# A change to a kernel

A Trainium2 kernel in raw Bass. Each change is traced through the code before it is run; then its result is given, and at the end why.

## The inputs

From the reference program:

~~~python
D_MODEL = 1024
BATCH = 1
SEQ = 256
DEPTH = 2
DEC_BATCH = 1
DEC_SEQ = 64
PAST_LEN = 512
CHUNK = 64
Q_BLOCK = 128
RET_HEADS = 4
RET_DK = D_MODEL // 16
RET_DV = 2 * RET_DK
DIFF_HEADS = 4
DIFF_DH = D_MODEL // 16
DIFF_DV = 2 * DIFF_DH
D_FF = ((8 * D_MODEL // 3 + 255) // 256) * 256
ROPE_THETA = 10000.0
EPS = 1e-6
N_SUB = 3
RET_QK_W = RET_HEADS * RET_DK
RET_V_W = RET_HEADS * RET_DV
DIFF_QK_W = DIFF_HEADS * 2 * DIFF_DH
DIFF_V_W = DIFF_HEADS * DIFF_DV
IN_SIZES = (RET_QK_W, RET_QK_W, RET_V_W, RET_V_W, DIFF_QK_W, DIFF_QK_W, DIFF_V_W)
D_IN = sum(IN_SIZES)
MIX_W = RET_V_W + DIFF_V_W
kernel_name = "hybrid_retention_diffattn_streaming_step"
_drawn_inputs = setup_inputs
def setup_inputs(seed: int = 0) -> dict:
    key = jax.random.key(seed)
    ks = jax.random.split(key, 20)
    f32 = jnp.float32
    nrm = lambda k, shp, s: jax.random.normal(k, shp, f32) * s
    return {
        "x_prompt": nrm(ks[0], (BATCH, SEQ, D_MODEL), 1.0),
        "x_sample": nrm(ks[1], (DEC_BATCH, DEC_SEQ, D_MODEL), 1.0),
        "cache_k": nrm(ks[2], (DEPTH, DEC_BATCH, PAST_LEN, DIFF_HEADS, 2, DIFF_DH), 1.0),
        "cache_v": nrm(ks[3], (DEPTH, DEC_BATCH, PAST_LEN, DIFF_HEADS, DIFF_DV), 1.0),
        "state_ret": nrm(ks[4], (DEPTH, DEC_BATCH, RET_HEADS, RET_DK, RET_DV), 0.5),
        "c_prompt": nrm(ks[5], (BATCH, D_MODEL), 1.0),
        "c_sample": nrm(ks[6], (DEC_BATCH, D_MODEL), 1.0),
        "w_ada": nrm(ks[7], (DEPTH, D_MODEL, N_SUB * 3 * D_MODEL), 0.5 * D_MODEL ** -0.5),
        "b_ada": nrm(ks[8], (DEPTH, N_SUB * 3 * D_MODEL), 0.01),
        "g_norm": 1.0 + nrm(ks[9], (DEPTH, N_SUB, D_MODEL), 0.01),
        "w_ff_up": nrm(ks[10], (DEPTH, 2, D_MODEL, 2 * D_FF), D_MODEL ** -0.5),
        "w_ff_down": nrm(ks[11], (DEPTH, 2, D_FF, D_MODEL), D_FF ** -0.5),
        "w_in": nrm(ks[12], (DEPTH, D_MODEL, D_IN), D_MODEL ** -0.5),
        "w_out": nrm(ks[13], (DEPTH, MIX_W, D_MODEL), MIX_W ** -0.5),
        "g_qk": 1.0 + nrm(ks[14], (DEPTH, 2, DIFF_DH), 0.01),
        "w_lambda": nrm(ks[15], (DEPTH, 4, DIFF_DH), 0.1),
        "g_sub": 1.0 + nrm(ks[16], (DEPTH, DIFF_DV), 0.01),
    }
def setup_inputs(seed=0):
    import zlib
    import numpy as np
    out = dict(_drawn_inputs(seed))
    spreads = {}
    factors = {'g_norm': 4.153, 'g_qk': 5.415, 'w_lambda': 8.0, 'g_sub': 23.549, 'cache_k': 8.0}
    for name, (base, spread) in spreads.items():
        noise = np.random.default_rng([zlib.crc32(name.encode()), seed]).standard_normal(out[name].shape)
        drawn = base * np.exp(spread * noise) if base else spread * noise
        out[name] = __import__('jax').numpy.asarray(drawn.astype(out[name].dtype))
    for name, factor in factors.items():
        out[name] = (out[name] * factor).astype(out[name].dtype)
    return out
~~~

## The kernel

This version passes the check below. Parts that the changes do not touch are left out, as marked.

~~~python
from contextlib import ExitStack
import concourse.bass as bass
from concourse import mybir
import numpy as np
F32 = mybir.dt.float32
F32R = mybir.dt.float32r
ALU = mybir.AluOpType
ACT = mybir.ActivationFunctionType
AX = mybir.AxisListType
P = 128
EPS = 1e-6
CHUNK = 64
PAST = 512
DEPTH = 2
D = 1024
SEQ = 256
DEC = 64
TOK = SEQ + DEC
# ... lines 19 to 22 left out
HEADS = 4
DH = 64
DV = 128
ROWS = [P, P, DEC]
TILE0 = [0, P, SEQ]
# ... lines 28 to 61 left out
MIX_ORDER = [(0, 0), (1, 0), (2, 0), (0, 1), (1, 1), (2, 1)]
MIX_BANK = [0, 1, 4, 2, 3, 5]
T_ID, T_SEL = 0, 128
T_DC, T_DS, T_RC, T_RS = 136, 328, 520, 904
T_MASK, T_RET, T_QDEC, T_KDEC = 1288, 1352, 2376, 2632
T_ALL = 2648
# ... lines 68 to 105 left out
def encoder(nc, x_prompt, x_sample, cache_k, cache_v, state_ret, c_prompt, c_sample, w_ada, b_ada, g_norm,
# ... lines 107 to 122 left out
    decay64 = [float(np.exp(CHUNK * np.log1p(-np.exp2(-5.0 - h)))) for h in range(HEADS)]
    with ExitStack() as ctx:
        def sb(name, shape, dt=F32):
            return ctx.enter_context(nc.sbuf_tensor(name, shape, dt))
        def sem(name):
            return ctx.enter_context(nc.semaphore(name))
# ... lines 129 to 135 left out
        tab = sb("tab", [P, T_ALL])
        ident = tab[:, T_ID:T_ID + P]
# ... lines 138 to 143 left out
        lam_s = sb("lam_s", [P, 8])
        layer_c = sb("layer_c", [P, 4])
        gsub_c = sb("gsub_c", [P, P])
        rope_c = sb("rope_c", [P, 2, 3, 64])
        rope_s = sb("rope_s", [P, 2, 3, 64])
        rstd, std = sb("rstd", [P, TOK]), sb("std", [P, TOK])
        eps_col = sb("eps_col", [P, 1])
        table_probe = sb("table_probe", [P, 1])
        minus_half = sb("minus_half", [P, 8])
        t_buf = sb("t_buf", [P, 2, TOK])
# ... lines 154 to 159 stand in the diff
        after_g = at + 2 * FB * TOK * 4
        ada_raw = [nc.alloc_sbuf_tensor_at(f"ada_raw{s}", [P, 1024], F32, offset=after_g + 4096 * s) for s in range(RING)]
        at_rows = after_g + 4096 * RING
# ... lines 163 to 171 left out
        arena = early = nc.alloc_sbuf_tensor_at("arena", [P, arena_size], F32, offset=at)
# ... lines 173 to 179 left out
        q_nat, k_nat, v_nat = region(3, 512), region(3, 512), region(3, 512)
        rqk_nat, rv_nat, gate_nat = region(3, 512), region(3, 512), region(3, 512)
        mix_at = at + used[0] * 4
        q_t, k_t = region(HEADS, TOK), region(HEADS, TOK)
# ... lines 184 to 186 left out
        cache_t = region(4, PAST)
        probs_at = used[0]
        scratch = region(4, 512)
        region(1, 2 * 2 * (PAST + DEC) - 2048)
        nat_b = region(2, 512)
# ... lines 192 to 194 left out
        state_out = rqk_nat.rearrange("p a b -> p (a b)")[:, 0:1024].rearrange("p (a b) -> p a b", a=2)
        used[0], arena_size = 0, 2 * KB * TOKS
        arena = nc.alloc_sbuf_tensor_at("late", [P, arena_size], F32, offset=h_at)
        cache_val, state_in = region(4, PAST), region(HEADS, DV)
        probs_t, q_dec, k_dec = region(2, 5 * P), region(HEADS, DEC), region(3, 256)
        arena = early
        ps = ctx.enter_context(nc.psum_tensor("ps", [P, 8, 512], F32))
# ... lines 202 to 232 left out
        var_ready = sem("var_ready")
# ... lines 234 to 242 left out
        cache_landed, values_landed = sem("cache_landed"), sem("values_landed")
# ... lines 244 to 248 left out
        copied = sem("copied")
        turned, turn_copied = sem("turned"), sem("turn_copied")
        kdec_ready = sem("kdec_ready")
# ... lines 252 to 257 stand in the diff
        p_turned, p_copied = sem("p_turned"), sem("p_copied")
        diff_done = sem("diff_done")
        diff_sq, diff_out = sem("diff_sq"), sem("diff_out")
        ret_scored, ret_decayed = sem("ret_scored"), sem("ret_decayed")
        ret_done, ret_sq, ret_out = sem("ret_done"), sem("ret_sq"), sem("ret_out")
        state_done, state_copied = sem("state_done"), sem("state_copied")
        mix_turned, mix_hi, mix_lo = sem("mix_turned"), sem("mix_hi"), sem("mix_lo")
        y_turned, y_copied = sem("y_turned"), sem("y_copied")
        block = ctx.enter_context(nc.Block())
        def wait_apart(eng, which, value):
            eng.wait_ge(which, value)
            eng.sem_inc(passed, 1)
# ... lines 270 to 290 left out
        def mod_col(g, sub, kind, kb):
            m = (sub * 3 + kind) * KB
            return mod[:, g, bass.ds(m + kb, 1)] if not isinstance(kb, int) else mod[:, g, m + kb:m + kb + 1]
        def block_of(a, i):
            return a[:, i, :] if isinstance(i, int) else a[:, bass.ds(i, 1), :].rearrange("p a b -> p (a b)")
        def key_tiles(qt):
# ... lines 297 to 313 stand in the diff
                             (c_rows[8:16, :], c_sample.rearrange("b (k p) -> (b k) p", p=P))):
                sp.dma_start(dst, src).then_inc(const_landed, 16)
            for l in range(DEPTH):
                sp.dma_start(param_rows[0:72, l, :], b_ada[l].rearrange("(r p) -> r p", p=P)).then_inc(bias_landed, 16)
                sp.dma_start(param_rows[72:96, l, :], g_norm[l].rearrange("s (k p) -> (s k) p", p=P)).then_inc(bias_landed, 16)
            for t in range(3):
                src = x_prompt[0, t * P:(t + 1) * P, :] if t < 2 else x_sample[0]
                sp.dma_start(x_nat[0:ROWS[t], t, :], src).then_inc(x_landed, 16)
# ... lines 322 to 399 left out
        def _(pe):
# ... lines 401 to 542 left out
            def in_step(l, i, turns, between=None):
# ... lines 544 to 548 left out
                for hf in range(2):
# ... lines 550 to 554 left out
                    for kk in range(2):
# ... lines 556 to 564 left out
                        if cb == 0:
                            pe.wait_ge(hl_ready, l * 3 * KB + KB + k + 1)
# ... lines 567 to 618 stand in the diff
                for h in range(HEADS):
                    if h == HEADS - 1:
                        wait_apart(pe, banks_free, l * STEPS + S_OUT + 2)
                    for j, (o, i0) in enumerate(((0, 0), (256, P))):
                        pe.matmul(ps[:, h, o:o + SEQ - i0], rqk_t[0:DH, HEADS + h, j * P:(j + 1) * P],
                                  rqk_t[0:DH, h, i0:SEQ], start=True, stop=True)
# ... lines 625 to 628 left out
            def retention(l):
# ... lines 630 to 632 left out
                for h in range(HEADS):
                    hv = slice(h * DV, (h + 1) * DV)
# ... lines 635 to 637 left out
                mm.then_inc(ret_done, 1)
                for h in range(HEADS):
                    hv, hd = slice(h * DV, (h + 1) * DV), slice(h * DH, (h + 1) * DH)
# ... lines 641 to 643 left out
                mm.then_inc(state_done, 1)
            def retention_sample(l):
                wait_apart(pe, ret_out, l * 3 + 1)
                sa = att[:, 0, 1536:1792].rearrange("p (h n) -> p h n", h=HEADS)
                for h in range(HEADS):
                    hv = slice(h * DV, (h + 1) * DV)
                    pe.matmul(ps[0:DEC, 0, hv], sa[0:DEC, h, :], rv_nat[0:DEC, 2, hv], start=True, stop=False)
                    mm = pe.matmul(ps[0:DEC, 0, hv], q_dec[0:DH, h, :], state_in[0:DH, h, :], start=False, stop=True)
                mm.then_inc(ret_done, 1)
# ... lines 653 to 661 stand in the diff
                u = s % 2
                half_ready(l, s, 0, hf)
# ... lines 664 to 690 left out
            for l in range(DEPTH):
                ffn(l, 0, S_UP1)
                for i in range(IN):
                    in_step(l, i, [TURN_AT.index((i, hf)) if (i, hf) in TURN_AT else None for hf in range(2)],
# ... lines 695 to 717 stand in the diff
                banks(l, S_OUT + 1, 0)
                wait_apart(pe, mix_lo, l * 6 + 3)
                out_half(l, 0, 0)
                wait_apart(pe, diff_out, l * 3 + 3)
# ... lines 722 to 740 left out
        def _(act):
# ... lines 742 to 744 left out
            for t in range(3):
                act.wait_ge(x_turned, t + 1)
                for half in range(2):
                    last = act.activation(x[:, 4 * half:4 * half + 4, TILE0[t]:TILE0[t] + ROWS[t]],
                                          ps[:, 2 * t + half, :].rearrange("p (b r) -> p b r", b=4)[:, :, 0:ROWS[t]],
                                          ACT.Copy)
                last.then_inc(x_copied, 1)
            act.wait_ge(x_copied, 3)
            def split(l, s, j=0):
# ... lines 754 to 757 left out
                for hf in range(2):
                    act.activation(w_hi[s % 2][:, hf * w:(hf + 1) * w], raw[s % 2][:, hf * w:(hf + 1) * w],
                                   ACT.Copy).then_inc(hi_ready, 1)
            def square(count, kb, u):
                act.activation(t_buf[:, u, :], block_of(x, kb), ACT.Square).then_inc(sq_ready, 1)
            def copy_rows(group):
# ... lines 764 to 766 left out
                act.activation(ada_rows[:], ps[:, 4 + group % 2, 0:256], ACT.Copy).then_inc(rows_copied, 1)
# ... lines 768 to 820 left out
            def ffn(l, f, s0):
# ... lines 822 to 827 left out
                if f == 0:
                    act.wait_ge(lam_sums, l + 1)
                    act.activation(lam_s[:, 2:4], lam_s[:, 0:2], ACT.Exp).then_inc(lam_exp, 1)
# ... lines 831 to 840 left out
            def copy_turned(l, n, dst):
                act.wait_ge(turned, l * 16 + n + 1)
                parts, blocks, rows = dst.shape
                act.activation(dst, ps[0:parts, 6 + n % 2, 0:blocks * P].rearrange("p (b r) -> p b r", b=blocks)
                               [:, :, 0:rows], ACT.Copy).then_inc(turn_copied, 1)
            for l in range(DEPTH):
# ... lines 847 to 854 left out
                for i in range(IN):
# ... lines 856 to 867 left out
                    for t in range(3):
                        src = ps[0:ROWS[t], b + t, :]
                        if kind in (DQ, DK):
                            c = cb * 3 + t
                            if c >= 2:
                                act.wait_ge(var_ready, l * 12 + c - 1)
                            act.activation(nat_b[0:ROWS[t], c % 2, :], src, ACT.Square).then_inc(nat_sq, 1)
                        elif kind != RQK:
                            dst = {DVAL: v_nat, RV: rv_nat, RG: gate_nat}[kind]
# ... lines 877 to 941 stand in the diff
                    act.wait_ge(mix_turned, l * 6 + m + 1)
                    act.activation(mix_hi_b[:, 4 * half:4 * half + 4, TILE0[t]:TILE0[t] + ROWS[t]],
                                   ps[:, MIX_BANK[m], :].rearrange("p (b r) -> p b r", b=4)[:, :, 0:ROWS[t]],
                                   ACT.Copy).then_inc(mix_hi, 1)
                for i in range(OUT):
                    if i < OUT - 1:
                        split(l, S_OUT + i + 2)
                    for m in (2 * i, 2 * i + 1):
                        n = (l * 3 + 1) * KB + m
                        scale_head(l * 3 + 2, m)
                        act.wait_ge(sq_used, KB + n - 1)
                        act.activation(t_buf[:, m % 2, :], x[:, m, :], ACT.Square).then_inc(sq_ready, 1)
# ... lines 954 to 956 left out
            for t in range(3):
                act.wait_ge(y_turned, t + 1)
                act.activation(x_nat[0:ROWS[t], t, :], ps[0:ROWS[t], 2 * t:2 * t + 2, :].rearrange("p a b -> p (a b)"),
                               ACT.Copy).then_inc(y_copied, 1)
        @block.vector
        def _(dve):
# ... lines 963 to 971 left out
            def split(l, s, j=0):
                nn = l * (STEPS // 2) + s // 2 + j
                w = half_cols(s)
                for hf in range(2):
                    dve.wait_ge(hi_ready, 4 * nn + 2 * (s % 2) + hf + 1)
                    cols = slice(hf * w, (hf + 1) * w - hf * pool_cols(s))
                    dve.tensor_tensor(w_lo[s % 2][:, cols], raw[s % 2][:, cols], w_hi[s % 2][:, cols], ALU.subtract)\
                        .then_inc(lo_ready, 1)
            def take(group):
# ... lines 981 to 984 left out
                dve.tensor_tensor(mod[:, :, m].rearrange("p g (j c) -> p g c j", c=2),
                                  ps[:, 7, 0:16].rearrange("p (c g j) -> p g c j", c=2, g=2),
                                  bias_t[:, layer, m].rearrange("p (j c) -> p c j", c=2).unsqueeze(1)
                                  .to_broadcast([P, 2, 2, 4]), ALU.add).then_inc(mod_taken, 1)
                dve.drain()
                if what == 1:
                    gain = gain_t[:, layer, sub * KB:(sub + 1) * KB].unsqueeze(1).to_broadcast([P, 2, KB])
                    dve.tensor_tensor(mod[:, :, m], mod[:, :, m], gain, ALU.mult)
                    dve.drain()
                elif what == 2 and sub != 1:
                    dve.tensor_scalar(mod[:, :, m], mod[:, :, m], 0.5, None, ALU.mult)
                    dve.drain()
# ... lines 997 to 1111 left out
            def add_eps(sums, width):
                dve.tensor_scalar(sums, sums, width * EPS, None, ALU.add).then_inc(var_ready, 1)
# ... lines 1114 to 1142 left out
            for l in range(DEPTH):
# ... lines 1144 to 1151 left out
                for i in range(IN):
# ... lines 1153 to 1162 left out
                    if kind in (DQ, DK):
# ... lines 1164 to 1169 left out
                        for t in range(3):
# ... lines 1171 to 1178 left out
                            if t < 2:
                                dve.drain()
                            else:
                                dve.drain().then_inc(banks_free, 1)
# ... lines 1183 to 1189 left out
                    elif kind == RQK:
                        for t in range(3):
                            rows = ROWS[t]
                            src = ps[0:rows, b + t, :].rearrange("p (q n w) -> p q n w", q=2, n=HEADS)
# ... lines 1194 to 1201 left out
                            dve.tensor_tensor(rqk_nat[0:rows, t, :], rqk_nat[0:rows, t, :], nat_a[0:rows, t % 2, :],
                                              ALU.add).then_inc(nat_ready, 1)
                            dve.drain()
                    else:
                        wait_apart(dve, copied, l * 9 + {DVAL: 3, RG: 6, RV: 9}[kind])
                    if kind not in (DQ, DK):
                        dve.drain().then_inc(banks_free, 1)
                dve.wait_ge(state_landed, 16 * l + 16)
                for t in range(3):
                    rows = ROWS[t]
                    kd = tab[0:rows, T_KDEC + 4 * t:T_KDEC + 4 * t + 4].unsqueeze(2).to_broadcast([rows, HEADS, DH])
                    last = dve.tensor_tensor(k_dec[0:rows, t, :].rearrange("p (n w) -> p n w", n=HEADS),
                                             rqk_nat[0:rows, t, 256:512].rearrange("p (n w) -> p n w", n=HEADS),
                                             kd, ALU.mult)
                last.then_inc(kdec_ready, 1)
                dve.wait_ge(ret_scored, l + 1)
                pa = att[:, 0, 0:1536].rearrange("p (h n) -> p h n", h=HEADS)
                rd = tab[:, T_RET:T_RET + 1024].rearrange("p (h n) -> p h n", h=HEADS)
                dve.tensor_tensor(pa[:, :, 0:SEQ], ps[:, 0:4, 0:SEQ], rd, ALU.mult)
                dve.tensor_tensor(pa[:, :, SEQ:SEQ + P], ps[:, 0:4, SEQ:SEQ + P], rd[:, :, 0:P], ALU.mult)
                dve.tensor_tensor(att[0:DEC, 0, 1536:1792].rearrange("p (h n) -> p h n", h=HEADS),
                                  ps[0:DEC, 6, 0:4 * DEC].rearrange("p (h n) -> p h n", h=HEADS),
                                  rd[0:DEC, :, 0:DEC], ALU.mult)
# ... lines 1225 to 1233 stand in the diff
                    power_back(l * 12 + 7 + t, sums, DV ** 0.5)
                    for h in range(HEADS):
                        hv = slice(h * DV, (h + 1) * DV)
                        last = dve.scalar_tensor_tensor(gate_nat[0:rows, t, hv], ps[0:rows, RET_BANK[t], hv],
                                                        sums[:, h:h + 1], gate_nat[0:rows, t, hv],
# ... lines 1239 to 1326 stand in the diff
                        diff_scale(2)
                    dve.wait_ge(mix_hi, l * 6 + m + 1)
                    tok = slice(TILE0[t], TILE0[t] + ROWS[t])
                    dve.tensor_tensor(mix_lo_b[:, 4 * half:4 * half + 4, tok],
                                      ps[:, MIX_BANK[m], :].rearrange("p (b r) -> p b r", b=4)[:, :, 0:ROWS[t]],
                                      mix_hi_b[:, 4 * half:4 * half + 4, tok], ALU.subtract).then_inc(mix_lo, 1)
                for i in range(OUT):
                    s = S_OUT + i
                    dve.wait_ge(step_done, l * STEPS + s + 3)
                    for m in range(2):
                        update(l, s, 0, 2 * (s % 2) + m, 1, 2 * i + m, 0)
                    dve.drain().then_inc(banks_free, 1)
# ... lines 1339 to 1348 left out
        def _(pool):
# ... lines 1350 to 1353 left out
            def split(l, s, j=0):
# ... lines 1355 to 1357 left out
                cols = slice(2 * w - pool_cols(s), 2 * w)
# ... lines 1359 to 1364 left out
            def add_squares(n, kb):
# ... lines 1366 to 1368 left out
                pool.drain()
# ... lines 1370 to 1386 left out
            def power(l, n, cols, rows):
                pool.wait_ge(var_ready, l * 12 + n + 1)
                v = small[0:rows, cols]
                pool.tensor_tensor(v, v, minus_half[0:rows, 0:cols.stop - cols.start], ALU.pow).then_inc(pow_ready, 1)
            def store(dst, src, done):
                pool.dma_start(dst, src).then_inc(done, 16)
            for l in range(DEPTH):
# ... lines 1394 to 1410 left out
                for t in range(3):
                    kd, vd = (kp_d, vp_d) if t < 2 else (ks_d, vs_d)
                    r = slice(t * P, (t + 1) * P) if t < 2 else slice(0, DEC)
                    store(kd[l, r, :], k_nat[0:ROWS[t], t, :], out_landed)
                    store(vd[l, r, :], v_nat[0:ROWS[t], t, :], out_landed)
                for n in range(6):
                    if n == 3:
# ... lines 1418 to 1424 stand in the diff
                ffn(l, 1, S_UP2)
            for t in range(3):
                pool.wait_ge(y_copied, t + 1)
# ... lines 1428 to 1445 left out
    for i, shape in enumerate(_OUTS):
# ... lines 1447 to 1450 left out
~~~

## The check

Each version is built for the chip and then run in the instruction-level simulator with its race detector on. The run must end, and the outputs must be finite and agree with the reference within bounds. A version can fail by a data race, a semaphore race, a deadlock, NaN or inf, wrong values, a read of memory that it has not written, or a refusal by the build. The simulator fills memory that was never written with NaN and refuses most reads of bytes that still belong to an earlier tile.

## Change 1, to the kernel above

~~~diff
--- before.py
+++ after.py
@@ -154,6 +154,8 @@
         f_buf = sb("f_buf", [P, 2, TOK])
         small = sb("small", [P, 64])
         shift_w = sb("shift_w", [P, 2, 2, 2])
+        unit_s = sb("unit_s", [P, 2, 40])
+        unit_e = sb("unit_e", [P, 3, 4])
         at = (nc.sbuf_base + 31) // 32 * 32
         g_hi = nc.alloc_sbuf_tensor_at("g_hi", [P, FB, TOK], F32R, offset=at)
         g_lo = nc.alloc_sbuf_tensor_at("g_lo", [P, FB, TOK], F32R, offset=at + FB * TOK * 4)
@@ -252,6 +254,7 @@
         out_landed = sem("out_landed")
         y_landed = sem("y_landed")
         scored = sem("scored")
+        own_first = sem("own_first")
         max_ready = sem("max_ready")
         exp_ready = sem("exp_ready")
         p_ready = sem("p_ready")
@@ -297,17 +300,32 @@
             if qt < 2:
                 return [(t * P, P, v_nat[:, t, :]) for t in range(qt + 1)]
             return [(t * P, P, cache_val[:, t, :]) for t in range(4)] + [(PAST, DEC, v_nat[:, 2, :])]
-        DIFF_TILES, DIFF_BANK = (1, 0, 2), (7, 0, 7)
+        DIFF_TILES, DIFF_BANK = (1, 0, 2), (7, 1, 7)
+        UNITS = ((1, (0, 1)), (1, (2, 3)), (0, (0, 1, 2, 3)), (2, (0, 1)), (2, (2, 3)))
+        NU = len(UNITS)
+        OWN_BANK = 0
         RET_BANK = (0, 1, 0)
         def head_sums(n, rows):
             o = 48 + 4 * (n % 4)
             return small[0:rows, o:o + HEADS]
         def score_bank(n):
-            return 4 if n % 2 == 0 else 2 if n < 8 else 0
-        def prob_tile(n, rows):
-            w = PAST + DEC
-            o = (n % 2) * 2 * w
-            return arena[0:rows, probs_at + o:probs_at + o + 2 * w].rearrange("p (c k) -> p c k", c=2)
+            return 4 if n % 2 == 0 else 2
+        def unit_keys(n):
+            qt = UNITS[n][0]
+            return (qt + 1) * P if qt < 2 else PAST
+        def prob_tile(n):
+            qt, heads = UNITS[n]
+            w = 512 if qt < 2 else PAST + DEC
+            o = probs_at + (n % 2) * 2 * (PAST + DEC)
+            return arena[:, o:o + 2 * w].rearrange("p (c k) -> p c k", c=2)
+        def head_probs(n, j):
+            w = unit_keys(n)
+            return prob_tile(n)[:, :, j * w:(j + 1) * w] if UNITS[n][0] < 2 else prob_tile(n)
+        def unit_cols(n, what):
+            nv = 2 * len(UNITS[n][1]) if UNITS[n][0] < 2 else 2
+            o = {"max": 0, "bias": 8, "sum": 16, "own_max": 24, "own_sum": 26, "rec": 28, "ratio": 32}[what]
+            nv = {"rec": nv // 2, "ratio": nv // 2}.get(what, nv)
+            return unit_s[:, n % 2, o:o + nv]
         @block.sync
         def _(sp):
             for dst, src in ((tab[:, 0:T_DC], tables[:, 0:T_DC]), (c_rows[0:8, :], c_prompt.rearrange("b (k p) -> (b k) p", p=P)),
@@ -567,52 +585,76 @@
                         for out, tok in outs:
                             mm = pe.matmul(out, h_lo[:, k, tok], wh, start=False, stop=(k == KB - 1))
                 mm.then_inc(step_done, 1)
-            def scores(l, qt, h, n):
-                rows = ROWS[qt]
+            def scores(l, n):
+                qt, heads = UNITS[n]
                 if n >= 2:
-                    wait_apart(pe, exp_ready, l * 12 + n - 1)
-                if n == 9:
-                    wait_apart(pe, diff_out, l * 3 + 2)
+                    wait_apart(pe, exp_ready, l * NU + n - 1)
+                bank, keys = score_bank(n), unit_keys(n)
+                for j, h in enumerate(heads):
+                    for c in range(2):
+                        cs = slice(c * DH, (c + 1) * DH)
+                        if qt < 2:
+                            out = ps[:, bank + c, j * keys:(j + 1) * keys]
+                        else:
+                            out = ps[j * DEC:(j + 1) * DEC, bank + c, 0:keys]
+                        pe.matmul(out, q_t[cs, h, TILE0[qt]:TILE0[qt] + ROWS[qt]],
+                                  (k_t if qt < 2 else cache_t)[cs, h, 0:keys], start=True, stop=(qt == 2))
+                    if qt < 2:
+                        for c in range(2):
+                            mm = pe.matmul(ps[:, bank + c, (j + 1) * keys - CHUNK:(j + 1) * keys], ident,
+                                           tab[:, T_MASK:T_MASK + CHUNK], start=False, stop=True)
+                if qt < 2:
+                    mm.then_inc(scored, 1)
+            def own_scores(l, n):
+                if n == 3:
+                    wait_apart(pe, ret_out, l * 3 + 3)
+                else:
+                    wait_apart(pe, p_copied, l * NU + n)
                 for c in range(2):
                     cs = slice(c * DH, (c + 1) * DH)
-                    q = q_t[cs, h, TILE0[qt]:TILE0[qt] + rows]
-                    k, keys = (k_t, (qt + 1) * P) if qt < 2 else (cache_t, PAST)
-                    mm = pe.matmul(ps[0:rows, score_bank(n) + c, 0:keys], q, k[cs, h, 0:keys], start=True, stop=True)
-                if qt < 2:
-                    mm.then_inc(scored, 1)
-            def own_scores(l, h, n):
-                wait_apart(pe, exp_ready, l * 12 + n)
-                for c in range(2):
-                    cs = slice(c * DH, (c + 1) * DH)
-                    mm = pe.matmul(ps[0:DEC, 2 + c, 0:DEC], q_t[cs, h, SEQ:TOK], k_t[cs, h, SEQ:TOK],
-                                   start=True, stop=True)
+                    for j, h in enumerate(UNITS[n][1]):
+                        mm = pe.matmul(ps[j * DEC:(j + 1) * DEC, OWN_BANK, c * DEC:(c + 1) * DEC],
+                                       q_t[cs, h, SEQ:TOK], k_t[cs, h, SEQ:TOK], start=True, stop=True)
+                    if c == 0:
+                        mm.then_inc(own_first, 1)
+                        wait_apart(pe, own_first, l * 2 + n - 2)
                 mm.then_inc(scored, 1)
-            def turn_probs(l, qt, h, n):
-                rows = ROWS[qt]
-                wait_apart(pe, p_ready, l * 12 + n + 1)
+            def turn_probs(l, n):
+                qt, heads = UNITS[n]
+                wait_apart(pe, p_ready, l * NU + n + 1)
                 if n >= 1:
-                    wait_apart(pe, p_copied, l * 12 + n)
+                    wait_apart(pe, p_copied, l * NU + n)
                 else:
                     wait_apart(pe, state_copied, l * 2 + 2)
-                pr = prob_tile(n, rows)
-                for i, (o, w, _) in enumerate(key_tiles(qt)):
-                    mm = pe.transpose(ps[0:w, 6, i * P:i * P + rows] if rows == P else
-                                      ps[0:w, 6, i * DEC:i * DEC + rows], pr[:, 0, o:o + w], ident[0:rows, 0:rows])
+                for i in range(4):
+                    mm = pe.transpose(ps[:, 6, i * P:(i + 1) * P], prob_tile(n)[:, 0, i * P:(i + 1) * P], ident)
+                if qt == 2:
+                    mm = pe.transpose(ps[0:DEC, OWN_BANK, 384:512], prob_tile(n)[:, 0, PAST:PAST + DEC], ident)
                 mm.then_inc(p_turned, 1)
-            def weigh(l, qt, h, n):
-                rows = ROWS[qt]
-                wait_apart(pe, p_copied, l * 12 + n + 1)
-                if n == 4:
-                    wait_apart(pe, ret_out, l * 3 + 3)
-                if n == 8:
+            def weigh(l, n):
+                qt, heads = UNITS[n]
+                wait_apart(pe, p_copied, l * NU + n + 1)
+                if n == 2:
+                    wait_apart(pe, ret_out, l * 3 + 2)
+                if n == 3:
+                    wait_apart(pe, values_landed, 16 * l + 16)
                     wait_apart(pe, diff_out, l * 3 + 1)
-                    wait_apart(pe, values_landed, 16 * l + 16)
-                kt = key_tiles(qt)
-                for i, (o, w, v) in enumerate(kt):
-                    mm = pe.matmul(ps[0:rows, DIFF_BANK[n // 4], h * DV:(h + 1) * DV],
-                                   probs_t[0:w, n % 2, i * rows:(i + 1) * rows],
-                                   v[0:w, h * DV:(h + 1) * DV], start=(i == 0), stop=(i == len(kt) - 1))
-                if h == HEADS - 1:
+                bank = DIFF_BANK[DIFF_TILES.index(qt)]
+                if qt < 2:
+                    for j, h in enumerate(heads):
+                        for i in range(qt + 1):
+                            o = (j * (qt + 1) + i) * P
+                            mm = pe.matmul(ps[:, bank, h * DV:(h + 1) * DV], probs_t[:, n % 2, o:o + P],
+                                           v_nat[:, i, h * DV:(h + 1) * DV], start=(i == 0), stop=(i == qt))
+                else:
+                    u = n - 3
+                    for i in range(5):
+                        w, v = (P, cache_val[:, i, :]) if i < 4 else (DEC, v_nat[:, 2, :])
+                        for j, h in enumerate(heads):
+                            mm = pe.matmul(ps[j * DEC:(j + 1) * DEC, bank, u * DV:(u + 1) * DV],
+                                           probs_t[0:w, n % 2, i * P + j * DEC:i * P + (j + 1) * DEC],
+                                           v[0:w, h * DV:(h + 1) * DV], start=(i == 0), stop=(i == 4))
+                if n in (1, 2, 4):
                     mm.then_inc(diff_done, 1)
             def ret_scores(l):
                 wait_apart(pe, banks_free, l * STEPS + S_OUT)
@@ -653,9 +695,12 @@
             def mix_turn(l, m):
                 t, half = MIX_ORDER[m]
                 for b in range(4):
-                    mm = pe.transpose(ps[:, MIX_BANK[m], b * P:b * P + ROWS[t]],
-                                      (gate_nat, q_nat)[half][0:ROWS[t], t, b * P:(b + 1) * P],
-                                      ident[0:ROWS[t], 0:ROWS[t]])
+                    rows = slice(0, ROWS[t])
+                    src = (gate_nat, q_nat)[half][rows, t, b * P:(b + 1) * P]
+                    if m == 5:
+                        rows = slice(b % 2 * DEC, b % 2 * DEC + DEC)
+                        src = q_nat[rows, 2, b // 2 * P:(b // 2 + 1) * P]
+                    mm = pe.transpose(ps[:, MIX_BANK[m], b * P:b * P + ROWS[t]], src, ident[rows, rows])
                 mm.then_inc(mix_turned, 1)
             def out_half(l, i, hf):
                 s = S_OUT + i
@@ -695,23 +740,22 @@
                             (lambda: select(FFN_GROUPS[l, 0][-1])) if i == 0 else None)
                 pe.wait_ge(turn_copied, l * 16 + 16)
                 ret_scores(l)
-                units = [(qt, h) for qt in DIFF_TILES for h in range(HEADS)]
-                scores(l, *units[0], 0)
+                scores(l, 0)
                 pe.wait_ge(ret_decayed, l + 1)
-                scores(l, *units[1], 1)
+                scores(l, 1)
                 retention(l)
-                for n, (qt, h) in enumerate(units):
-                    turn_probs(l, qt, h, n)
-                    if n + 2 < 12 and n != 7:
-                        scores(l, *units[n + 2], n + 2)
-                    weigh(l, qt, h, n)
-                    if n == 7:
-                        scores(l, *units[n + 2], n + 2)
-                    if 8 <= n + 2 < 12:
-                        own_scores(l, units[n + 2][1], n + 2)
+                for n in range(NU):
+                    turn_probs(l, n)
+                    if n + 2 < NU:
+                        scores(l, n + 2)
+                    if n == 3:
+                        own_scores(l, 4)
+                    weigh(l, n)
+                    if n == 1:
+                        retention_sample(l)
                     if n == 2:
-                        retention_sample(l)
-                wait_apart(pe, exp_ready, l * 12 + 12)
+                        own_scores(l, 3)
+                wait_apart(pe, diff_out, l * 3 + 2)
                 for m in range(5):
                     mix_turn(l, m)
                 banks(l, S_OUT, 0)
@@ -877,65 +921,54 @@
                             act.activation(dst[0:ROWS[t], t, :], src, ACT.Silu if kind == RG else ACT.Copy)\
                                 .then_inc(copied, 1)
                 def exps(n):
-                    qt = DIFF_TILES[n // 4]
-                    rows, sm = ROWS[qt], 16 * (n % 2)
-                    act.wait_ge(max_ready, l * 12 + n + 1)
-                    pr = prob_tile(n, rows)
+                    qt, heads = UNITS[n]
+                    act.wait_ge(max_ready, l * NU + n + 1)
+                    bank, keys = score_bank(n), unit_keys(n)
                     for c in range(2):
-                        bias = small[0:rows, sm + 4 + c:sm + 5 + c]
-                        keys = (qt + 1) * P if qt < 2 else PAST
-                        last = act.activation(pr[:, c, 0:keys], ps[0:rows, score_bank(n) + c, 0:keys], ACT.Exp, bias=bias,
-                                              scale=DH ** -0.5, accum_out=small[0:rows, sm + 8 + c:sm + 9 + c])
+                        for j in range(len(heads) if qt < 2 else 1):
+                            v = c * len(heads) + j if qt < 2 else c
+                            bias = unit_cols(n, "bias")[:, v:v + 1]
+                            last = act.activation(head_probs(n, j)[:, c, 0:keys], ps[:, bank + c, j * keys:(j + 1) * keys],
+                                                  ACT.Exp, bias=bias, scale=DH ** -0.5,
+                                                  accum_out=unit_cols(n, "sum")[:, v:v + 1])
                         if qt == 2:
-                            last = act.activation(pr[:, c, PAST:PAST + DEC], ps[0:rows, 2 + c, 0:DEC], ACT.Exp,
-                                                  bias=bias, scale=DH ** -0.5,
-                                                  accum_out=small[0:rows, sm + 10 + c:sm + 11 + c])
+                            last = act.activation(prob_tile(n)[:, c, PAST:PAST + DEC],
+                                                  ps[:, OWN_BANK, c * DEC:(c + 1) * DEC], ACT.Exp,
+                                                  bias=bias, scale=DH ** -0.5, accum_out=unit_cols(n, "own_sum")[:, c:c + 1])
                     last.then_inc(exp_ready, 1)
-                def head_squares(n, rows, slot, bank):
-                    sums = head_sums(n, rows)
-                    for h in range(HEADS):
-                        hv = slice(h * DV, (h + 1) * DV)
-                        last = act.activation(nat_b[0:rows, slot, hv], ps[0:rows, bank, hv], ACT.Square,
-                                              accum_out=sums[:, h:h + 1])
-                    return last
+                def head_square(n, rows, bank, cols):
+                    act.wait_ge(var_ready, l * 12 + 6 + n - 1)
+                    return act.activation(nat_b[0:rows, n % 2, 0:cols], ps[0:rows, bank, 0:cols], ACT.Square)
                 def diff_square(i):
-                    rows = ROWS[DIFF_TILES[i]]
                     act.wait_ge(diff_done, l * 3 + i + 1)
-                    if i == 0:
-                        act.wait_ge(ret_out, l * 3 + 3)
-                    else:
-                        act.wait_ge(diff_out, l * 3 + i)
-                    head_squares(3 + i, rows, 0, DIFF_BANK[i]).then_inc(diff_sq, 1)
+                    head_square(3 + i, P, DIFF_BANK[i], 512 if i < 2 else 256).then_inc(diff_sq, 1)
                 def ret_square(t):
-                    head_squares(t, ROWS[t], t % 2, RET_BANK[t]).then_inc(ret_sq, 1)
+                    head_square(t, ROWS[t], RET_BANK[t], 512).then_inc(ret_sq, 1)
+                def copy_probs(n):
+                    act.wait_ge(p_turned, l * NU + n + 1)
+                    last = act.activation(probs_t[:, n % 2, 0:512], ps[:, 6, :], ACT.Copy)
+                    if UNITS[n][0] == 2:
+                        last = act.activation(probs_t[0:DEC, n % 2, 512:640], ps[0:DEC, OWN_BANK, 384:512], ACT.Copy)
+                    last.then_inc(p_copied, 1)
                 exps(0)
+                exps(1)
                 act.wait_ge(ret_done, l * 2 + 1)
                 ret_square(0)
                 ret_square(1)
                 act.wait_ge(state_done, l + 1)
                 act.activation(state_out[0:DH, 0, :], ps[0:DH, 6, :], ACT.Copy).then_inc(state_copied, 1)
-                for n in range(12):
-                    qt = DIFF_TILES[n // 4]
-                    if n == 0:
-                        exps(1)
-                    act.wait_ge(p_turned, l * 12 + n + 1)
-                    kt, rows = key_tiles(qt), ROWS[qt]
-                    full = len(kt) - (qt == 2)
-                    last = act.activation(probs_t[:, n % 2, 0:full * rows], ps[:, 6, 0:full * rows], ACT.Copy)
-                    if qt == 2:
-                        last = act.activation(probs_t[0:DEC, n % 2, full * rows:(full + 1) * rows],
-                                              ps[0:DEC, 6, full * rows:(full + 1) * rows], ACT.Copy)
-                    last.then_inc(p_copied, 1)
-                    if n == 7:
-                        diff_square(1)
-                    if 0 < n < 11:
-                        exps(n + 1)
-                    if n == 3:
-                        act.wait_ge(ret_done, l * 2 + 2)
-                        act.wait_ge(ret_out, l * 3 + 1)
-                        ret_square(2)
-                    if n == 5:
-                        diff_square(0)
+                copy_probs(0)
+                exps(2)
+                copy_probs(1)
+                act.wait_ge(ret_done, l * 2 + 2)
+                ret_square(2)
+                diff_square(0)
+                copy_probs(2)
+                diff_square(1)
+                exps(3)
+                copy_probs(3)
+                exps(4)
+                copy_probs(4)
                 diff_square(2)
                 ready_sqrt()
                 for m, (t, half) in enumerate(MIX_ORDER):
@@ -1225,9 +1258,15 @@
                 dve.tensor_tensor(q_dec[0:DH], rqk_t[0:DH, 0:HEADS, SEQ:TOK],
                                   tab[0:DH, T_QDEC:T_QDEC + 256].rearrange("p (h n) -> p h n", h=HEADS),
                                   ALU.mult).then_inc(ret_decayed, 1)
+                def sums_of(n, rows, heads):
+                    sums = head_sums(n, rows)[:, 0:heads]
+                    dve.tensor_reduce(sums, nat_b[0:rows, n % 2, 0:heads * DV].rearrange("p (n w) -> p n w", n=heads),
+                                      AX.X, ALU.add)
+                    dve.drain()
+                    return sums
                 def ret_sums(t):
                     dve.wait_ge(ret_sq, l * 3 + t + 1)
-                    add_eps(head_sums(t, ROWS[t]), DV)
+                    add_eps(sums_of(t, ROWS[t], HEADS), DV)
                 def ret_scale(t):
                     rows = ROWS[t]
                     sums = head_sums(t, rows)
@@ -1239,88 +1278,84 @@
                                                         ALU.mult, ALU.mult)
                     last.then_inc(ret_out, 1)
                 def diff_sums(i):
-                    rows = ROWS[DIFF_TILES[i]]
                     dve.wait_ge(diff_sq, l * 3 + i + 1)
-                    add_eps(head_sums(3 + i, rows), DV)
+                    heads = 4 if i < 2 else 2
+                    sums = sums_of(3 + i, P, heads)
+                    dve.tensor_tensor(sums, sums, unit_e[:, i, 0:heads], ALU.add).then_inc(var_ready, 1)
                 def diff_scale(i):
-                    qt = DIFF_TILES[i]
-                    rows = ROWS[qt]
-                    sums = head_sums(3 + i, rows)
+                    heads = 4 if i < 2 else 2
+                    sums = head_sums(3 + i, P)
                     power_back(l * 12 + 10 + i, sums)
-                    for h in range(HEADS):
+                    for h in range(heads):
                         hv = slice(h * DV, (h + 1) * DV)
-                        last = dve.scalar_tensor_tensor(q_nat[0:rows, qt, hv], ps[0:rows, DIFF_BANK[i], hv],
-                                                        sums[:, h:h + 1], gsub_c[0:rows, :],
-                                                        ALU.mult, ALU.mult)
+                        last = dve.scalar_tensor_tensor(q_nat[:, DIFF_TILES[i], hv], ps[:, DIFF_BANK[i], hv],
+                                                        sums[:, h:h + 1], gsub_c[:], ALU.mult, ALU.mult)
                     last.then_inc(diff_out, 1)
                 def maxima(n):
-                    qt = DIFF_TILES[n // 4]
-                    rows, sm = ROWS[qt], 16 * (n % 2)
-                    dve.wait_ge(scored, l * 12 + n + 1)
-                    keys = (qt + 1) * P if qt < 2 else PAST
-                    src = ps[0:rows, score_bank(n):score_bank(n) + 2, 0:keys]
+                    qt, heads = UNITS[n]
+                    dve.wait_ge(scored, l * NU + n + 1)
+                    bank, keys = score_bank(n), unit_keys(n)
+                    mx = unit_cols(n, "max")
                     if qt < 2:
-                        m = tab[0:rows, T_MASK:T_MASK + 64].unsqueeze(1).to_broadcast([rows, 2, 64])
-                        last = src[:, :, keys - CHUNK:keys]
-                        dve.tensor_tensor(last, last, m, ALU.add)
+                        dve.tensor_reduce(mx.rearrange("p (c h) -> p c h", c=2),
+                                          ps[:, bank:bank + 2, :].rearrange("p c (h k) -> p c h k", k=keys), AX.X, ALU.max)
+                    else:
+                        own = unit_cols(n, "own_max")
+                        dve.tensor_reduce(mx, ps[:, bank:bank + 2, :], AX.X, ALU.max)
+                        dve.tensor_reduce(own, ps[:, OWN_BANK, 0:2 * DEC].rearrange("p (c k) -> p c k", c=2), AX.X, ALU.max)
                         dve.drain()
-                    dve.tensor_reduce(small[0:rows, sm:sm + 2], src, AX.X, ALU.max)
+                        dve.tensor_tensor(mx, mx, own, ALU.max)
+                    dve.drain()
+                    dve.tensor_scalar(unit_cols(n, "bias"), mx, -DH ** -0.5, None, ALU.mult).then_inc(max_ready, 1)
+                def combine(n):
+                    qt, heads = UNITS[n]
+                    dve.wait_ge(exp_ready, l * NU + n + 1)
+                    sums, rec, ratio = unit_cols(n, "sum"), unit_cols(n, "rec"), unit_cols(n, "ratio")
                     if qt == 2:
-                        dve.tensor_reduce(small[0:rows, sm + 2:sm + 4], ps[0:rows, 2:4, 0:DEC], AX.X, ALU.max)
+                        dve.tensor_tensor(sums, sums, unit_cols(n, "own_sum"), ALU.add)
                         dve.drain()
-                        dve.tensor_tensor(small[0:rows, sm:sm + 2], small[0:rows, sm:sm + 2],
-                                          small[0:rows, sm + 2:sm + 4], ALU.max)
+                    nv = sums.shape[1] // 2
+                    dve.reciprocal(rec, sums[:, nv:2 * nv])
+                    e = DIFF_TILES.index(qt)
+                    first = heads[0] if qt < 2 else n - 3
+                    dve.scalar_tensor_tensor(unit_e[:, e, first:first + nv], sums[:, 0:nv], DV * EPS, sums[:, 0:nv],
+                                             ALU.mult, ALU.mult)
                     dve.drain()
-                    dve.tensor_scalar(small[0:rows, sm + 4:sm + 6], small[0:rows, sm:sm + 2], -DH ** -0.5, None,
-                                      ALU.mult).then_inc(max_ready, 1)
+                    dve.scalar_tensor_tensor(ratio, sums[:, 0:nv], lam_s[:, 5:6], rec, ALU.mult, ALU.mult)
+                    dve.drain()
+                    for j in range(nv):
+                        pr = head_probs(n, j)
+                        last = dve.scalar_tensor_tensor(pr[:, 0, :], pr[:, 1, :], ratio[:, j:j + 1], pr[:, 0, :],
+                                                        ALU.mult, ALU.add)
+                    last.then_inc(p_ready, 1)
                 maxima(0)
-                for n in range(12):
-                    qt, h = DIFF_TILES[n // 4], n % 4
-                    rows, sm = ROWS[qt], 16 * (n % 2)
-                    keys = (qt + 1) * P if qt < 2 else PAST + DEC
-                    dve.wait_ge(exp_ready, l * 12 + n + 1)
-                    sums, rec = small[0:rows, sm + 8:sm + 10], small[0:rows, sm + 12:sm + 14]
-                    if qt == 2:
-                        dve.tensor_tensor(sums, sums, small[0:rows, sm + 10:sm + 12], ALU.add)
-                        dve.drain()
-                    dve.reciprocal(rec, sums)
-                    dve.drain()
-                    dve.tensor_scalar(rec[:, 1:2], rec[:, 1:2], lam_s[0:rows, 5:6], None, ALU.mult)
-                    pr = prob_tile(n, rows)
-                    dve.tensor_scalar(pr[:, 0, 0:keys], pr[:, 0, 0:keys], rec[:, 0:1], None, ALU.mult)
-                    dve.drain()
-                    dve.scalar_tensor_tensor(pr[:, 0, 0:keys], pr[:, 1, 0:keys], rec[:, 1:2], pr[:, 0, 0:keys],
-                                             ALU.mult, ALU.add).then_inc(p_ready, 1)
-                    if n == 7:
-                        diff_sums(1)
-                    if n + 1 < 12:
-                        maxima(n + 1)
-                    if n == 0:
-                        dve.wait_ge(state_done, l + 1)
-                        for hh in range(HEADS):
-                            hv = slice(hh * DV, (hh + 1) * DV)
-                            last = dve.scalar_tensor_tensor(state_out[0:DH, 1, hv], state_in[0:DH, hh, :], decay64[hh],
-                                                            ps[0:DH, 7, hv], ALU.mult, ALU.add)
-                        last.then_inc(state_copied, 1)
-                        ret_sums(0)
-                    if n == 1:
-                        ret_scale(0)
-                        dve.drain()
-                        ret_sums(1)
-                    if n == 2:
-                        ret_scale(1)
-                    if n == 3:
-                        ret_sums(2)
-                    if n == 4:
-                        ret_scale(2)
-                    if n == 5:
-                        diff_sums(0)
-                    if n == 6:
-                        diff_scale(0)
-                        dve.drain()
-                    if n == 7:
-                        diff_scale(1)
-                        dve.drain()
+                maxima(1)
+                combine(0)
+                ret_sums(0)
+                ret_sums(1)
+                dve.wait_ge(state_done, l + 1)
+                for hh in range(HEADS):
+                    hv = slice(hh * DV, (hh + 1) * DV)
+                    last = dve.scalar_tensor_tensor(state_out[0:DH, 1, hv], state_in[0:DH, hh, :], decay64[hh],
+                                                    ps[0:DH, 7, hv], ALU.mult, ALU.add)
+                last.then_inc(state_copied, 1)
+                combine(1)
+                maxima(2)
+                ret_scale(0)
+                ret_scale(1)
+                ret_sums(2)
+                diff_sums(0)
+                combine(2)
+                diff_scale(0)
+                dve.drain()
+                ret_scale(2)
+                diff_sums(1)
+                maxima(3)
+                combine(3)
+                maxima(4)
+                diff_scale(1)
+                dve.drain()
+                combine(4)
                 diff_sums(2)
                 for m, (t, half) in enumerate(MIX_ORDER):
                     if m == 3:
@@ -1418,7 +1453,7 @@
                         wait_apart(pool, state_copied, l * 2 + 2)
                         for part, dst in ((0, sp_d), (1, ss_d)):
                             store(dst[l], state_out[0:DH, part, :].rearrange("p (h e) -> p h e", h=HEADS), out_landed)
-                    power(l, 6 + n, slice(48 + 4 * (n % 4), 52 + 4 * (n % 4)), ROWS[n] if n < 3 else ROWS[DIFF_TILES[n - 3]])
+                    power(l, 6 + n, slice(48 + 4 * (n % 4), (52 if n < 5 else 50) + 4 * (n % 4)), ROWS[n] if n < 3 else P)
                 for kb in range(1, KB):
                     add_squares(KB + (l * 3 + 1) * KB, kb)
                 pool.wait_ge(out_landed, l * 128 + 128)
~~~

### Trace

1. Hunks in order.
- `unit_s` [P,2,40] and `unit_e` [P,3,4] in SBUF.
- Semaphore `own_first`.
- `UNITS` (5 units), `DIFF_BANK` (7,1,7), `OWN_BANK` 0, score banks 4/5 (even n) and 2/3 (odd n), column helpers.
- PE `scores` (mask by matmul), `own_scores` (bank 0), `turn_probs` (banks 6, 0), `weigh` (banks 7, 1).
- `mix_turn` for m=5 reads `q_nat` partitions 0:64 or 64:128.
- PE order; wait `diff_out >= l*3+2`.
- ACT `exps`, `head_square`, `copy_probs`, new order.
- DVE `sums_of`, `ret_sums`.
- DVE `diff_sums`, `diff_scale`, `maxima`, `combine`, new order.
- Pool `power` columns and rows.

2. Space and shapes. Growth is 368 bytes per partition; the total cannot be formed. `unit_cols` ends at 32+4=36 < 40. `prob_tile` slots start at 0 and 1152, inside the 2304 reserved. `probs_t` holds 640 columns. These fit.

3. Counts per layer. `scored`: units 0,1,2 from `scores`, units 3,4 from `own_scores`, 5 in order. `own_first` waits l*2+1, l*2+2. `var_ready` order on DVE: ret 0, 1, 2, diff 0, 1, 2, giving 7..12, matching `power(l, 6+n)` waiting `l*12+7+n`. `head_square(n)` waits `l*12+5+n`: the sums of n-2, last reader of slot n%2. Counts agree.

4. Deadlock? The tight chain: `own_scores(3)` waits `ret_out>=3` (`ret_scale(2)`), which follows `combine(2)` and `diff_scale(0)`; these need `exps(2)` and `diff_square(0)`, which needs `weigh(1)`, all earlier. ACT `diff_square(1)` needs `weigh(2)`, waiting `p_copied>=3` and `ret_out>=2`, both earlier. `own_scores(4)` waits `p_copied>=4`, which needs `turn_probs(3)`, issued just before. Pool at n==3 waits `state_copied`, already raised. No cycle appears.

5. Written-bits in `scores`, qt<2. For head j: `start=True` into bank+0, then bank+1, then both mask matmuls with `start=False` on the last 64 columns. Head j+1's start clears the bank's bits only after head j's mask is added. The Trainium skill (PSUM) states that a first matmul clears bits, not data, so head j survives. In `weigh` for qt==2 the two heads sit on partitions 0:64 and 64:128, different quadrants, independent groups. `ident @ mask` adds the [128,64] mask as before.

6. Row tiles within one bank. The Trainium skill (PSUM) warns that writes from different row tiles into one bank need synchronisation.
- `scores`: c=0 (rows 0:64) goes to bank+0, c=1 (rows 64:128) to bank+1. Then the full 128-row mask matmul writes bank+0 and bank+1 with no wait; the next head's 64-row matmul follows into the same banks. The full-array matmul overlaps both row groups, and the measured collision concerns different row tiles of one tiling mode. Unit 1: head 2 c=0 bank 2 rows 0:64, head 3 again rows 0:64. No pair of disjoint row tiles shares a bank.
- `own_scores`: c=0 and c=1 both write bank 0; `mm.then_inc(own_first, 1)` and the wait separate them.
- `mix_turn` m=5: `rows = slice(b % 2 * DEC, b % 2 * DEC + DEC)`. b=0 reads partitions 0:64, b=1 reads 64:128, b=2 0:64, b=3 64:128, with `ident[rows, rows]` on the same partitions. All four write `ps[:, MIX_BANK[5], ...]`, bank 5, all 128 partitions, columns 0:64, 128:192, 256:320, 384:448. The row tile comes from the operands' start partition, so b=0 is row tile 0 and b=1 row tile 64. The only semaphore is `mm.then_inc(mix_turned, 1)` after b=3. Is there a wait between b=0 and b=1? None is printed, and the whole function body is printed. Two row tiles write the same bank and quadrants, unordered. Before the change all four used rows 0:64. This is a PSUM bank conflict on every layer, met at the end of layer 0's mixer.

7. Cross-engine banks, earlier in time.
- Banks 0/1: ACT `ret_square(0/1)` precede `ret_sq`, which DVE `ret_sums` waits for before `ret_scale`. `retention_sample` waits `ret_out>=1`. `weigh(2)` into bank 1 waits `ret_out>=2`. Closed.
- Bank 0 with units 3, 4: `own_scores(3)` follows `ret_out>=3`. `maxima(3)` precedes `exps(3)` via `max_ready`; the transpose into 384:512 waits `p_ready>=4`, after `exp_ready>=4`. `own_scores(4)` waits `p_copied>=4`. `mix_turn(0)` follows `weigh(4)`, waiting `p_copied>=5`. Closed.
- Bank 7: `weigh(0)` follows `turn_probs(0)`'s `state_copied>=2`; `weigh(3)` waits `diff_out>=1`. Bank 1 mix waits `diff_out>=2`.
- Score banks: `scores(n)` waits `exp_ready>=n-1`. Mix banks 4, 2, 3 follow `turn_probs(4)`'s `p_ready>=5`. `scores(1)` follows `ret_decayed`.
- Bank 6: ACT's state copy and DVE's bank 7 read are in different banks.

8. SBUF reuse.
- `prob_tile` slot 0: `exps(2)` follows `copy_probs(0)`, whose `p_turned>=1` covers the transposes' reads. `exps(3)` follows `copy_probs(2)`; `exps(4)` follows `copy_probs(3)`. Closed.
- `probs_t` slot: `copy_probs(2)` waits `p_turned>=3`, raised by a PE instruction after `weigh(0)`; the Trainium skill (PSUM) states matmuls complete in program order.
- `unit_s` slot 0: `maxima(2)` overwrites bias after `combine(0)` waited `exp_ready>=1`; `exps(2)` overwrites sums after `max_ready>=3`, past drains following `combine(0)`. `ratio` in `combine(2)` is written after drains. Closed.
- `unit_e`: `combine(1)` writes [0,2:4], then drains before `diff_sums(0)`; e=2 columns 0,1 written by units 3,4 and only 0:2 read.
- `head_sums(4)` reuses columns 48:52 of n=0: `ret_scale(0)` is several drains earlier. n=2 holds 64 rows; n=3..5 hold 128 rows, written by `sums_of` before `power`. `diff_scale(2)` reads columns 0:2 only.
- `q_nat[:, 2, 0:256]` written on 128 rows after all q transposes.
- First layer: `head_square(0)` waits `var_ready>=5`, not 6. Slot 0's last earlier reader is c=4, fifth increment if the left-out lines count so; `ret_done` follows `turn_copied` as well. The deciding lines are left out.
- Consecutive `ret_scale(0)`, `ret_scale(1)` lost a drain; they touch disjoint sums and gate tiles. `power_back` is left out.

9. Values. The row is S0·(p0/S0 + λp1/S1); RMS scaling cancels S0 with eps term DV·EPS·S0², as `unit_e` holds. For m=5, b = 2u+j maps to head 2u+j at partitions j·64, columns u·128, matching `weigh`. The arithmetic is consistent.

10. Forecast. Counts, waits and arithmetic close, and nothing earlier fails on the printed lines. The one open fault is step 6: alternating row tiles writing bank 5 in `mix_turn` m=5 with no semaphore between them, present on every schedule, while the same hazard in `own_scores` is guarded by `own_first`. The run should be stopped as a PSUM bank conflict. A pass remains possible if the detector orders these transposes by queue.

Verdict before the run: it fails with a data race (chance of passing: 42 in 100).

### Result

The version failed with a data race.

~~~text
PsumBankConflict: PSUM bank conflict (core 0): PE WRITE(ps) and the earlier PE WRITE(ps) both use PSUM bank 5, partitions 0-31, and nothing orders them: the earlier instruction is PE instruction #2591 and engine PE is only synchronized with PE instructions through #2558. PSUM collision: two Tensor Engine matmuls from different row tiles (stationary operands at SBUF partitions 0 and 64, tiling mode 64x128) write the same PSUM bank quadrant (partitions 0-127 and 0-127) without ordering. The PE array runs different row tiles of one tiling mode concurrently; on trn2 this is NRT error 1004 (PSUM_COLLISION) at 4 or more fp32 columns per matmul and silently wrong sums at 1-2 columns.
Prior Instruction I-4312 :  PE Matmult out=[dt.float32@ps_set+2560:[[4096, 128], [1, 64]]] in=[dt.float32@tab_set:[[2648, 64], [1, 64]], dt.float32@arena_73_set+1024:[[22320, 64], [1, 128]]] start_tensor_calc=True stop_tensor_calc=True is_transpose=True tile_size=(64, 128) tile_position=(0, 0) 
Current Instruction I-4313 :  PE Matmult out=[dt.float32@ps_set+2688:[[4096, 128], [1, 64]]] in=[dt.float32@tab_set+169536:[[2648, 64], [1, 64]], dt.float32@arena_73_set+1429504:[[22320, 64], [1, 128]]] start_tensor_calc=True stop_tensor_calc=True is_transpose=True tile_size=(64, 128) tile_position=(64, 0) 
~~~

## Trying a fix

Step 6 found this fault: bank 5 is `MIX_BANK[5]`, and I-4312 at `tile_position=(0, 0)` and I-4313 at (64, 0) are `mix_turn`'s b=0 and b=1. A repair must group equal row tiles and wait on PE's completion between the groups, as `own_scores` does.

~~~diff
--- before.py
+++ after.py
@@ -618,5 +618,5 @@
                     if c == 0:
                         mm.then_inc(own_first, 1)
-                        wait_apart(pe, own_first, l * 2 + n - 2)
+                        wait_apart(pe, own_first, l * 3 + n - 2)
                 mm.then_inc(scored, 1)
             def turn_probs(l, n):
@@ -695,5 +695,8 @@
             def mix_turn(l, m):
                 t, half = MIX_ORDER[m]
-                for b in range(4):
+                for b in (0, 2, 1, 3):
+                    if m == 5 and b == 1:
+                        mm.then_inc(own_first, 1)
+                        wait_apart(pe, own_first, l * 3 + 3)
                     rows = slice(0, ROWS[t])
                     src = (gate_nat, q_nat)[half][rows, t, b * P:(b + 1) * P]
~~~

Blocks 0 and 2 share row tile 0, and the wait on block 2's increment orders both before blocks 1 and 3. `own_first` now rises three times a layer, so the waits are l*3+1, l*3+2 and l*3+3, all raised and awaited on PE. Each block keeps its columns, and block 3 still carries `mix_turned`. The main risk is a later fault hidden so far: the output projection, layer 1's reuse of buffers, or the values. Chance of passing: 75 in 100.

The patched version passed the check.

In this run the checker reported no bank conflict and the outputs agreed; the patched version was not run on a chip. The patch cures the fault: blocks 0 and 2 complete before blocks 1 and 3 start. It gives up the overlap of the two row tiles. Grouping equal row tiles was a choice and not a must, as the try put it: a wait at each change of row tile, or a separate bank for each row tile, would also remove the conflict (neither was tried). The loop order (0, 2, 1, 3) also applies to the other values of m, where it changes no block's columns. The two edits were tested only together.

## Why change 1 failed

The rule that step 6 cites and the message states is this: different row tiles of one tiling mode must not write one bank quadrant without synchronisation. Before the change all four transposes started at partition 0, one row tile, so queue order was enough.

The fault is one that a chip meets too: the message gives error 1004 at 4 or more fp32 columns per matmul, and each transpose writes 64 (not run on a chip).

The trace in hindsight. The forecast was right, by the right cause. Step 6 decided it: "Two row tiles write the same bank and quadrants". Step 8's `head_square(0)` wait on `var_ready>=5` rested on left-out lines, as did `power_back`; step 2 formed no space total. The result settles step 10's doubt: queue order does not excuse these transposes. The patched version keeps `scores` and the `var_ready` waits unchanged, and in `own_scores` alters only the count awaited on `own_first`. So the checker accepts step 6's full-array mask matmul beside 64-row matmuls and the open points of step 8; that settles nothing about the chip.

To carry over. When a change makes matmuls or transposes with no wait between them take operands from different start partitions (here 0 and 64), list each one's output bank and quadrants. Two different row tiles of one tiling mode that write one bank quadrant need a semaphore wait or an explicit drain that orders them, or a change that removes the clash, such as separate banks or one full 128-partition instruction.
